# A change to a kernel

A Trainium2 kernel in raw Bass. Each change is traced through the code before it is run; then its result is given, and at the end why.

## The inputs

From the reference program:

~~~python
D_MODEL = 1024
BATCH = 1
SEQ = 512
DEPTH = 2
GRID_W = 64
CTX_LEN = 256
N_MIXERS = 4
HEAD_DIM = 64
ROPE_THETA = 10000.0
Q_BLOCK = 128
NORM_EPS = 1e-6
NEG_INF = -1e30
DA_HEADS = D_MODEL // (2 * HEAD_DIM)
DA_V_DIM = 2 * HEAD_DIM
SWA_HEADS = D_MODEL // HEAD_DIM
SWA_KV_HEADS = 4
SWA_WINDOW = 128
GA_HEADS = D_MODEL // HEAD_DIM
GA_KV_HEADS = 4
NA_HEADS = D_MODEL // HEAD_DIM
NA_ROWS = 8
NA_COLS = 16
N_GROUPS = 4
EXPERTS_PER_GROUP = 8
N_EXPERTS = N_GROUPS * EXPERTS_PER_GROUP
TOP_K = 2
D_EXPERT = D_MODEL // 2
MOE_BLOCK = 128
DEPTH_2 = 1
N_MIX_HEADS = D_MODEL // HEAD_DIM
HEADS_PER_MIXER = N_MIX_HEADS // 4
GROUP_WIDTH = HEADS_PER_MIXER * HEAD_DIM
MOBA_BLOCK = 256
MOBA_TOPK = 3
MLA_Q_RANK = D_MODEL // 4
MLA_KV_RANK = D_MODEL // 8
MLA_NOPE = HEAD_DIM
MLA_ROPE = HEAD_DIM // 2
MLA_V = HEAD_DIM
DILATED_BRANCHES = ((128, 1), (512, 4), (2048, 16))
SWA_KV_HEADS_2 = 2
SWA_KV_WIDTH = SWA_KV_HEADS_2 * HEAD_DIM
D_FF = 4 * D_MODEL
EPS = 1e-6
NEG = -1e30
def setup_inputs(seed=0):
    out = dict(first_inputs(seed))
    for name, value in second_inputs(seed + 1).items():
        if name != "x":
            out[name + "_2"] = value
    return out
def setup_inputs(seed=0):
    import zlib
    import numpy as np
    out = dict(_drawn_inputs(seed))
    spreads = {}
    factors = {'norm1_g': 5.55,
     'norm2_g': 3.397,
     'a_subln_g': 3.884,
     'b_sink': 8.0,
     'moe_router_g_b': 4.532,
     'moe_router_e_b': 7.262,
     'attn_norm_g_2': 2.968,
     'moba_q_g_2': 8.0,
     'moba_k_g_2': 8.0,
     'mla_qlat_g_2': 8.0,
     'mla_kvlat_g_2': 6.88,
     'mla_q_g_2': 8.0,
     'mla_k_g_2': 8.0,
     'dil_q_g_2': 8.0,
     'dil_k_g_2': 8.0,
     'swa_q_g_2': 8.0,
     'swa_k_g_2': 8.0,
     'group_out_g_2': 3.757,
     'mlp_norm_g_2': 3.669,
     'swa_sinks_2': 64.0}
    for name, (base, spread) in spreads.items():
        noise = np.random.default_rng([zlib.crc32(name.encode()), seed]).standard_normal(out[name].shape)
        drawn = base * np.exp(spread * noise) if base else spread * noise
        out[name] = jnp.asarray(drawn.astype(out[name].dtype))
    for name, factor in factors.items():
        out[name] = (out[name] * factor).astype(out[name].dtype)
    return out
~~~

## The kernel

This version passes the check below. Parts that the changes do not touch are left out, as marked.

~~~python
import math
from contextlib import ExitStack
import numpy as np
import concourse.bass as bass
from concourse import mybir
F32 = mybir.dt.float32
I32 = mybir.dt.int32
ALU = mybir.AluOpType
ACT = mybir.ActivationFunctionType
AX = mybir.AxisListType
P = 128
D = 1024
KD = D // P
SEQ, CTX = 512, 256
TX, TC = SEQ // P, CTX // P
NT = TX + TC
HD = 64
NH = D // HD
HALVES = (slice(0, HD), slice(HD, P))
NCHUNK = 512
# ... lines 21 to 35 left out
    both = np.stack([np.concatenate([cos, cos], -1), np.concatenate([-sin, sin], -1)])
# ... lines 37 to 75 left out
    rows = np.arange(NT * P).reshape(NT, P).T
# ... lines 77 to 110 left out
def rsqrt_mean(v, link, out, std, ss, tmp, scale, std_ready=None, gain=1.0):
# ... lines 112 to 129 left out
    heads, width = src.shape[1], src.shape[2]
    pairs = width // (2 * half)
    link(nc.vector.tensor_tensor(out, src, middle(cos, heads), ALU.mult))
    for side in range(2):
# ... lines 134 to 147 left out
    first = KD * SUMMED_GROUPS[0]
# ... lines 149 to 158 left out
def enter_layer_0(nc, e, h_t, q_t, k_t, v, row, stored, next_loads):
    columns = (4, 0, 1, 2, 3, 5)
    groups, width = MOD_GROUPS, 4 * NCHUNK
# ... lines 162 to 170 left out
    after = [range(due[x - 1] if x else KD, due[x]) for x in range(n_spots)]
# ... lines 172 to 176 left out
    ring, w_ring = 3, 2
    ahead = 4
    stats = [slice(0, 4), slice(4, NT)]
    with Phase(nc, "qkv0") as ph:
# ... lines 181 to 188 left out
        mul = ph.sb("mul", [P, 2, KD])
        eps = ph.sb("eps", [P, 1])
        ss, std, rstd, tmp = (ph.sb(x, [P, NT]) for x in ("ss", "std", "rstd", "tmp"))
        w = ph.sb("w", [P, w_ring, KD, NCHUNK])
        rope = ph.sb("rope", [P, 2, SEQ])
        both = ph.sb("both", [P, halves])
# ... lines 195 to 214 left out
        def block_of(i, side, half):
            if i < pairs:
                t, _, one, two = heads_of_pair(i)
                return t[:, (one, two)[side], half * halves:(half + 1) * halves]
            n0 = NCHUNK + 2 * P * side
            return v[:, i - pairs + blocks * half, n0:n0 + 2 * P]
        def weights_of(i, side, k0):
            if i >= pairs:
                return w[:, 1, k0:k0 + 4, 2 * P * side:2 * P * (side + 1)]
            n0 = (i % 2 + 2 * side) * P
# ... lines 225 to 233 left out
        x_in = [ph.sem(f"x_in{t}") for t in range(NT // 2)]
# ... lines 235 to 242 left out
        def _(sp):
            w_view = e["a_w_qkv"][0].rearrange("(k p) n -> p k n", p=P)
            def load_slice(z):
# ... lines 246 to 255 left out
                if g == 0:
                    u, side = k // 2, k % 2
                    n0 = side * D + u * 2 * P
# ... lines 259 to 261 left out
                n0 = g % 3 * width
                sp.dma_start(mod_w[:, mod_slot(z), :], src[:, k, n0:n0 + width]).then_inc(
                    mod_in[mod_slot(z)], 16)
            def load_bias(g):
                if g >= 2:
                    sp.wait_ge(s["rows_done"], g - 1)
                for j in range(4):
                    n0 = g % 3 * width + j * NCHUNK
# ... lines 270 to 290 left out
            def store_rows(g):
                sp.wait_ge(s["rows_done"], g + 1)
                of = 1 if g in SUMMED_GROUPS else 2
                for j in range(4):
                    n0 = g * width + j * NCHUNK
# ... lines 296 to 343 left out
        def _(pe):
# ... lines 345 to 460 left out
            def product(i, x):
                a, b = PRODUCTS[x]
                columns = weights_of(i, a // 2, 4 * (a % 2)) if a < 4 else weight_sum(i, a - 4)
# ... lines 464 to 520 left out
        def _(dve):
# ... lines 522 to 565 left out
                v_.tensor_scalar(x_hat[:, t % 2, :], e["res"][:, t, :], rstd[:, t:t + 1], None,
                                 ALU.mult).then_inc(s["hat_done"], 1)
            def inverse_roots(part):
                cols = stats[part]
# ... lines 570 to 656 left out
            def rotate(i):
                t, _, one, two = heads_of_pair(i)
# ... lines 659 to 695 left out
        def _(act):
# ... lines 697 to 705 left out
            def root(part):
                cols = stats[part]
# ... lines 708 to 774 left out
        ss, root, part = (ph.sb(x, [P, 8]) for x in ("ss", "root", "part"))
# ... lines 776 to 987 left out
def window_attention(nc, e, q_t, k_t, v, o_t, sinks, masks, tables_in, p, next_loads):
# ... lines 989 to 1007 left out
    first = [0]
    for parts in batches:
        first.append(first[-1] + len(parts))
    with Phase(nc, "swa") as ph:
# ... lines 1012 to 1016 left out
        sq, n_g, add = (ph.sb(x, [P, D]) for x in ("sq", "n_g", "add"))
# ... lines 1018 to 1110 left out
        def _(dve):
# ... lines 1112 to 1142 left out
            def add_products(i, c):
# ... lines 1144 to 1149 left out
                cols = slice(c * NCHUNK, (c + 1) * NCHUNK)
                dst = e["res"][:, TC + i, cols]
                v_.tensor_tensor(p["part"], acc[:], p["gate"][:, cols], ALU.mult).then_inc(s["taken"], 1)
                dve.wait_ge(s["taken"], j + 1)
                v_.tensor_tensor(dst, dst, p["part"], ALU.add).then_inc(s["added"], 1)
# ... lines 1155 to 1165 left out
            link(v_.scalar_tensor_tensor(p["mul"][:], p["mul"][:], 1.0, n_g[:], ALU.add, ALU.mult))
# ... lines 1167 to 1218 left out
def finish_out_1(nc, e, o_t, q_t, k_t, logits, ring, p):
    last = TX - 1
    with Phase(nc, "out1") as ph:
        n_rstd, n_tmp = ph.sb("n_rstd", [P, TX]), ph.sb("n_tmp", [P, TX])
# ... lines 1223 to 1282 left out
        def _(dve):
# ... lines 1284 to 1292 left out
            def add_products(c):
                cols = slice(c * NCHUNK, (c + 1) * NCHUNK)
                dst = e["res"][:, TC + last, cols]
                dve.wait_ge(s["mm_done"], c + 1)
                link(v.tensor_tensor(p["part"], acc[c][:], p["gate"][:, cols], ALU.mult))
                v.tensor_tensor(dst, dst, p["part"], ALU.add).then_inc(s["added"], 1)
# ... lines 1299 to 1302 left out
            some, one = slice(0, last), slice(last, TX)
# ... lines 1304 to 1319 left out
        def _(act):
# ... lines 1321 to 1327 left out
            def square(c):
                cols = slice(c * NCHUNK, (c + 1) * NCHUNK)
# ... lines 1330 to 1344 left out
def load_out_weights(sp, w_dram, w, loaded, first=0):
    view = w_dram.rearrange("(k p) n -> p k n", p=P)
    for c in range(2):
        for half in range(2):
# ... lines 1349 to 1353 left out
def project_out(nc, e, name, o, tiles, heads, gain, gain_scale, w_dram, gate, norm_gain, shift_scale,
# ... lines 1355 to 1357 left out
    with Phase(nc, name) as ph:
# ... lines 1359 to 1367 left out
        first = 1 if ready else 0
        place = ready["order"] if quarter else range(nt)
        o_t = None if gain is None else ph.sb("o_t", [P, 2, KD, P])
        gates = ph.sb("gates", [P, len(vecs), D]) if vecs else None
# ... lines 1372 to 1375 left out
        ss, std, rstd, tmp = (ph.sb(x, [P, nt, hh]) for x in ("ss", "std", "rstd", "tmp"))
        n_ss, n_std, n_rstd, n_tmp = (ph.sb(x, [P, nt]) for x in ("n_ss", "n_std", "n_rstd", "n_tmp"))
        part = ph.sb("part", [P, NCHUNK])
        n_g = ph.sb("n_g", [P, D])
        mul, add = (ph.sb(x, [P, len(vecs), D]) if vecs else None for x in ("mul", "add"))
# ... lines 1381 to 1398 left out
        side = lambda t: 0 if t >= TC else 1
# ... lines 1400 to 1446 left out
        def _(act):
# ... lines 1448 to 1465 left out
            def copy_o(i):
                for half in range(2):
# ... lines 1468 to 1470 left out
                    nc.scalar.copy(o_t[:, i % 2, 4 * half:4 * half + 4, :],
                                   tp[half][:]).then_inc(s["tp_read"], 1)
            def copy_h(i):
                for half in range(2):
# ... lines 1475 to 1481 left out
                    nc.scalar.copy(dst, n_tp[half][:]).then_inc(s["n_tp_read"], 1)
            def square_and_root(i):
                act.wait_ge(s["added"], 2 * i + 2)
                nc.scalar.activation(n_sq[:], e["res"][:, tiles[i], :], ACT.Square,
                                     accum_out=n_ss[:, i:i + 1]).then_inc(s["n_sq_done"], 1)
# ... lines 1487 to 1508 left out
        def _(dve):
# ... lines 1510 to 1535 left out
            def add_products(i):
                for c in range(2):
# ... lines 1538 to 1540 left out
                    cols = slice(c * NCHUNK, (c + 1) * NCHUNK)
                    dst = e["res"][:, tiles[i], cols]
# ... lines 1543 to 1550 left out
            def normalise_tile(i):
                t = tiles[i]
                dve.wait_ge(s["n_sq_done"], i + 1)
                one = slice(i, i + 1)
# ... lines 1555 to 1561 left out
                if not vecs:
                    v.scalar_tensor_tensor(out, e["res"][:, t, :], n_rstd[:, one], n_g[:], ALU.mult,
                                           ALU.mult).then_inc(s["h_done"], 1)
# ... lines 1565 to 1571 left out
                v.tensor_tensor(out, out, add_by_k[side(t)], ALU.add).then_inc(s["h_done"], 1)
# ... lines 1573 to 1594 left out
        def _(pe):
            def turn_o(i):
                pe.wait_ge(s["o_done"], i + 1)
                for half in range(2):
                    if i >= 1:
                        pe.wait_ge(s["tp_read"], 2 * i - 1 + half)
# ... lines 1601 to 1605 left out
            def products(i, c):
                if gain is not None:
                    pe.wait_ge(s["tp_read"], 2 * i + 2)
# ... lines 1609 to 1619 left out
            def turn_h(i):
                pe.wait_ge(s["h_done"], i + 1)
                for half in range(2):
                    if i >= 1:
                        pe.wait_ge(s["n_tp_read"], 2 * i - 1 + half)
# ... lines 1625 to 1629 left out
            def route_tile(i):
# ... lines 1631 to 1634 left out
                pe.wait_ge(s["n_tp_read"], 2 * i + 2)
# ... lines 1636 to 1661 left out
def route(nc, e, layer, tiles, logits, r, ring):
    nt = len(tiles)
    with Phase(nc, f"route{layer}") as ph:
        before, lanes, rowid, half, rev = (e[x] for x in ("before", "lanes", "rowid", "half", "rev"))
# ... lines 1666 to 1668 left out
        both = ph.sb("both", [P, nt + 1, NE])
# ... lines 1670 to 1675 left out
        spare = ph.ps("spare", [P, P])
# ... lines 1677 to 1755 left out
RING = 3
ROOT_GUESS = float(0x5f3759df)
def weight_ring(nc, layer, early_down):
    sems = lambda name: [nc.alloc_semaphore(f"moe{layer}_{name}{b}") for b in range(RING)]
    one = lambda name: nc.alloc_semaphore(f"moe{layer}_{name}")
# ... lines 1761 to 1767 stand in the diff
        nc.sbuf_tensor(f"moe{ring['layer']}_{name}{b}", shape, F32, side="right"))
def add_first_slot(nc, ring):
    for name in ("wg", "wu", "wd"):
# ... lines 1771 to 1775 left out
def add_last_results(nc, ring):
    for name, shape, dt in (("y", [P, NCHUNK], F32), ("hit", [P, P], F32), ("share", [P, 1], F32),
                            ("y_idx", [P, 1], I32)):
        ring[name] = ring["second"].enter_context(
            nc.sbuf_tensor(f"moe{ring['layer']}_last_{name}", shape, dt, side="right"))
def add_other_slots(nc, ring):
# ... lines 1782 to 1786 left out
    ring["xg"] = [ring["scope"].enter_context(
        nc.sbuf_tensor(f"moe{ring['layer']}_xg{b}", [P, D // 2], F32, side="right")) for b in range(2)]
def gather_tokens(nc, e, ring, b, places, last_token):
    token_halves = e["h_dram"].rearrange("r (h d) -> (r h) d", h=2)
    nc.gpsimd.indirect_dma_start(
        ring["xg"][b][:], None, token_halves, bass.IndirectOffsetOnAxis(ap=places, axis=0),
        bounds_check=last_token, oob_is_err=False).then_inc(ring["x_in"][b], 16)
# ... lines 1794 to 1796 left out
def next_chunks(ring, widths):
    parts = [ring["wg"][0], ring["wu"][0], ring["wd"][0], ring["wg"][2], ring["wu"][2]]
    return [flat(part)[:, 0:KD * n].rearrange("p (k n) -> p k n", k=KD)
# ... lines 1800 to 1808 stand in the diff
    rows = e["y_dram"].rearrange("r (h d) -> (r h) d", h=2)
    nc.gpsimd.indirect_dma_start(
        rows, bass.IndirectOffsetOnAxis(ap=ring["y_idx"][:], axis=0), ring["y"][:], None,
        bounds_check=rows.shape[0] - 1, oob_is_err=False).then_inc(ring["last_out"], 16)
def load_expert(sp, e, ring, b, x):
    load_gate(sp, e, ring["layer"], ring, b, x)
    load_up(sp, e, ring["layer"], ring, b, x)
    load_down(sp, e, ring["layer"], ring, b, x)
def load_gate(sp, e, layer, ring, b, x):
    rows = e["moe_w_gate"][layer].rearrange("x (p c k) n -> x p (c k n)", c=2, k=4)
    src = rows[x] if isinstance(x, int) else rows[bass.ds(x, 1)].rearrange("o p n -> (o p) n")
    sp.dma_start(ring["wg"][b][:].rearrange("p c k n -> p (c k n)"), src).then_inc(ring["g_in"][b], 16)
def load_up(sp, e, layer, ring, b, x):
    rows = e["moe_w_up"][layer].rearrange("x (p c k) n -> x p (c k n)", c=2, k=4)
    src = rows[x] if isinstance(x, int) else rows[bass.ds(x, 1)].rearrange("o p n -> (o p) n")
    sp.dma_start(ring["wu"][b][:].rearrange("p c k n -> p (c k n)"), src).then_inc(ring["u_in"][b], 16)
def load_down(sp, e, layer, ring, b, x):
# ... lines 1826 to 1831 stand in the diff
    sp.dma_start(next_chunks(ring, widths)[c], part).then_inc(ring["next_in"][c], 16)
def enter_1_loads(e, ring, sp):
    (mul, add), (gates, rest) = ([x[:, i] for i in range(2)] for x in next_vectors(ring))
    sp.dma_start(rest[:, 0, :], bcast_rows(e["norm1_g"][1])).then_inc(ring["vec_in"][0], 16)
    for x in range(2):
        shift, scale = norm_vectors(e, 1, 0)(x)
        sp.dma_start(mul[:, x, :], bcast_rows(scale)).then_inc(ring["vec_in"][x], 16)
# ... lines 1839 to 1843 left out
def while_left(eng, nx, n, one):
# ... lines 1845 to 1848 left out
def experts(nc, e, layer, tiles, r, ring, head, next_loads):
# ... lines 1850 to 1852 left out
    last = NE - 1
    extra_slot, extra_fill = [2, 0], [last // RING + 1, last // RING + 2]
    last_slot, last_fill = last % RING, last // RING + 1
# ... lines 1856 to 1858 left out
    with Phase(nc, f"moe{layer}") as ph:
        wg, wu, wd = ring["wg"], ring["wu"], ring["wd"]
        xg, x_in = ring["xg"], ring["x_in"]
# ... lines 1862 to 1874 left out
        first, more = (ph.sb(x, [P, 2, nt]) for x in ("first", "more"))
# ... lines 1876 to 1886 left out
        down = [ph.ps(f"down{b}", [P, NCHUNK]) for b in range(2)]
        x_slots = h_tp[:, 2:4, 0:nx]
        x_idx_l, xg_l, xg_t_l = ph.sb("x_idx_l", [P, 1], I32), ring["y"], ph.sb("xg_t_l", [P, 4, 2, TB])
# ... lines 1890 to 1900 stand in the diff
        block = ph.block()
# ... lines 1902 to 1907 left out
        def _(sp):
            def refill(done, b, x):
                sp.wait_ge(s["gated"], done)
                load_gate(sp, e, layer, ring, b, x)
# ... lines 1912 to 1918 stand in the diff
            load_down(sp, e, layer, ring, held, held)
# ... lines 1920 to 1927 left out
                    refill(last - 1 + 2 * i2 + b, extra_slot[b], x)
# ... lines 1929 to 1934 stand in the diff
            next_loads(e, ring, sp)
        @block.gpsimd
        def _(pool):
# ... lines 1938 to 1945 left out
            def gather_last():
                nc.gpsimd.tensor_copy(x_idx_l[:], r["index"][:, 0, last:last + 1]).then_inc(
                    s["idx_l_done"], 1)
                pool.wait_ge(s["idx_l_done"], 1)
# ... lines 1950 to 1992 left out
            pool.sem_inc(s["landed"], 1)
            pool.wait_ge(y_out[1], 16 * (NE // 2 - 1 + (n + 1) // 2))
            pool.sem_inc(s["landed"], 1)
            pool.wait_ge(x_in[0], 16 * (NE // 2 + 1 + (n + 1) // 2))
            pool.wait_ge(x_in[1], 16 * (NE // 2 + (n + 1) // 2))
            pool.wait_ge(x_in_l, 16)
            pool.sem_inc(s["landed"], 1)
        @block.tensor
        def _(pe):
# ... lines 2002 to 2005 left out
            def turn_last():
# ... lines 2007 to 2010 left out
                tr.then_inc(s["turned_l"], 1)
# ... lines 2012 to 2020 left out
            def collect_extra():
                pe.wait_ge(s["x_tables_done"], 2)
                pe.wait_ge(s["read_h"], 2)
                for j in range(2 * nt):
                    a, i = j // nt, j % nt
                    for side in range(2):
                        mm = nc.tensor.matmul(x_slots[HALVES[side]], lane[:, a, i, :],
# ... lines 2028 to 2030 left out
            def one_block(i, b, turn, spare, z, fill, collected=True, turned_last=True):
                pe.wait_ge(ring["g_in"][z], 16 * fill)
                pe.wait_ge(s["read_x"], i + 1)
                if spare:
                    pe.wait_ge(s["hid_done"], i - 1)
                expand(gate, wg[z], b, s["gated"], xg_t[b])
                pe.wait_ge(ring["u_in"][z], 16 * fill)
                expand(up, wu[z], b, s["upped"], xg_t[b])
                pe.wait_ge(x_in[1 - b], 16 * (turn + 1 + b))
                if turned_last:
# ... lines 2041 to 2047 stand in the diff
                for k in range(2):
                    tr = nc.tensor.transpose(h_tp[:, k, :], hid[:, k:HF:2], e["ident"][:])
                tr.then_inc(s["turned_h"], 1)
                pe.wait_ge(ring["d_in"][z], 16 * fill)
# ... lines 2052 to 2059 stand in the diff
                                                  start=(k, h) == (0, 0), stop=(k, h) == (1, 1))
                mm.then_inc(s["downed"], 1)
            busy_array(nc, e, down[1], 16)
            pe.wait_ge(x_in[0], 16)
# ... lines 2064 to 2080 left out
            pe.wait_ge(s["read_l"], 1)
            pe.wait_ge(s["hid_done"], i)
            pe.wait_ge(ring["g_in"][last_slot], 16 * last_fill)
# ... lines 2084 to 2093 stand in the diff
                act.wait_ge(s["turned_x"], i + 1)
                nc.scalar.copy(xg_t[b][:].rearrange("p k c n -> p k (c n)"), x_tp[:]).then_inc(
                    s["read_x"], 1)
            def one_block(i, b, spare, more=True):
                act.wait_ge(s["gated"], i + 1)
                if spare:
# ... lines 2100 to 2108 left out
            for i in range(last):
                one_block(i, i % 2, i >= 1)
                if i == 2:
                    act.wait_ge(s["turned_l"], 1)
                    nc.scalar.copy(xg_t_l[:].rearrange("p k c n -> p k (c n)"), x_tp[:]).then_inc(
                        s["read_l"], 1)
# ... lines 2115 to 2117 left out
                for j in range(2):
                    one_block(last + 2 * i2 + j, (last + j) % 2, True)
# ... lines 2120 to 2126 stand in the diff
        def _(dve):
            v = nc.vector
            link = Chain(dve, s["x_step"])
            def token_weights():
                group, one = chosen[:, 0], chosen[:, 1]
                link(v.tensor_reduce(group, r["tg"][:], AX.X, ALU.add))
                link(v.reciprocal(group, group))
                link(v.tensor_scalar(one, r["gap"][:], 1.0, None, ALU.add))
                link(v.reciprocal(one, one))
                link(v.tensor_tensor(r["weight"][:, 0, 0:nt], one, group, ALU.mult))
# ... lines 2137 to 2145 left out
                link(v.tensor_tensor(ring["share"][:], own[:, 0], own[:, 1], ALU.add))
            def last_hits():
                link(v.tensor_copy(token[:, 0:1], r["index"][:, 0, last:last + 1]))
                link(v.tensor_tensor(token[:, 0:1], token[:, 0:1], e["half"][:], ALU.subtract))
                link(v.tensor_scalar(token[:, 0:1], token[:, 0:1], BIG, 0.5, ALU.add, ALU.mult))
                link(v.tensor_scalar(token[:, 0:1], token[:, 0:1], float(-head * P), None, ALU.add))
                v.tensor_scalar(ring["hit"][:], iota, token[:, 0:1], None, ALU.is_equal).then_inc(
# ... lines 2153 to 2208 left out
            def one_block(i, b, spare):
# ... lines 2210 to 2220 left out
                dve.wait_ge(s["downed"], i + 1)
                if spare:
                    dve.wait_ge(s["y_free"], i - 1)
                nc.vector.tensor_copy(y[b][:], down[b][:]).then_inc(s["y_done"], 1)
# ... lines 2225 to 2244 left out
            link(v.reciprocal(sig[:], sig[:]))
            link(v.tensor_tensor(sig[:], sig[:], gate[b][:, 0:HF], ALU.mult))
# ... lines 2247 to 2265 stand in the diff
    return lambda v: (mod_part(e, layer, part)(v), mod_part(e, layer, part + 1)(v))
def routing_tables(nc, stack, scope, layer, nt):
# ... lines 2268 to 2275 left out
def layer_0(nc, e, stack):
# ... lines 2277 to 2281 left out
    with sb("a_buffer", [P, NT * D], F32) as buffer:
        h_t = buffer[:].rearrange("p (k n) -> p k n", k=KD)
        o = buffer[:].rearrange("p (t d) -> p t d", t=NT)
        with sb("a_q", [P, 8, NT * P], F32) as q_t, sb("a_k", [P, 8, NT * P], F32) as k_t, \
# ... lines 2286 to 2289 left out
            def lam_load(sp):
                sp.dma_start(lam_v[:].rearrange("p a d -> p (a d)"),
                             e["a_lam"][0].rearrange("a d -> (a d)").partition_broadcast(P)).then_inc(
# ... lines 2293 to 2314 left out
def enter_layer_1(nc, e, r, ring, h_t, q_t, k_t, v_t, next_loads):
    tiles = [*range(TC, NT), *range(TC)]
    items = [(i, c) for i, t in enumerate(tiles) for c in ([0, 1, 2] if t >= TC else [2])]
    first = [next(j for j, it in enumerate(items) if it[0] == i) for i in range(NT)] + [len(items)]
    side = lambda t: 0 if t >= TC else 1
    with Phase(nc, "qkv1") as ph:
        w = next_chunks(ring, [NCHUNK] * 3)
        (mul, add), (gates, rest) = ([x[:, i] for i in range(2)] for x in next_vectors(ring))
# ... lines 2323 to 2326 left out
        ys = ph.sb("ys", [P, 2, D])
        h, sq = (ph.sb(x, [P, D]) for x in ("h", "sq"))
        eps = ph.sb("eps", [P, 1])
        ss, std, rstd, tmp = (ph.sb(x, [P, NT]) for x in ("ss", "std", "rstd", "tmp"))
# ... lines 2331 to 2341 left out
        def _(sp):
# ... lines 2343 to 2346 left out
            sp.wait_ge(ring["last_out"], 16)
            sp.dma_start(ys[:], src[tiles[1]]).then_inc(s["y_in"], 16)
            sp.dma_start(gates[:, 0, :], bcast_rows(mod_part(e, 0, 5)(0))).then_inc(s["gates_in"], 16)
            load_chunk(sp, ring, e["b_w_qkv"][0], [NCHUNK] * 3, 2)
            sp.dma_start(gates[:, 1, :], bcast_rows(mod_part(e, 0, 5)(1))).then_inc(s["gates_c_in"], 16)
            for i in range(2, NT):
                sp.wait_ge(s["combined"], i - 1)
                sp.dma_start(ys[:], src[tiles[i]]).then_inc(s["y_in"], 16)
            next_loads(sp)
        @block.scalar
        def _(act):
# ... lines 2358 to 2360 left out
                nc.scalar.activation(sq[:], e["res"][:, tiles[i], :], ACT.Square,
                                     accum_out=ss[:, i:i + 1]).then_inc(s["sq_done"], 1)
# ... lines 2363 to 2365 left out
            def copy_h(i):
                t = tiles[i]
                for half in range(2):
                    act.wait_ge(s["n_tp_done"], 2 * i + half + 1)
                    nc.scalar.copy(h_t[:, 4 * half:4 * half + 4, t * P:(t + 1) * P],
                                   n_tp[half][:]).then_inc(s["n_tp_read"], 1)
            def copy_heads(j):
# ... lines 2373 to 2378 left out
                else:
                    cols = slice((t - TC) * P, (t - TC + 1) * P)
                    nc.scalar.activation(q_t[:, 4 * c:4 * c + 4, cols], tp[j % 2][:], ACT.Copy,
                                         scale=-0.125).then_inc(s["tp_read"], 1)
# ... lines 2383 to 2395 left out
        def _(dve):
# ... lines 2397 to 2399 left out
            def combine(i):
# ... lines 2401 to 2405 left out
                link(v.tensor_tensor(a, a, gates[:, side(t), :], ALU.mult))
                v.tensor_tensor(res, res, a, ALU.add).then_inc(s["combined"], 1)
            def norm(i):
                t, one = tiles[i], slice(i, i + 1)
                x = side(t)
                if i in (0, TX):
                    dve.wait_ge(ring["vec_in"][x], 16 * (3 - x))
                    link(v.scalar_tensor_tensor(mul[:, x, :], mul[:, x, :], 1.0, g, ALU.add, ALU.mult))
                dve.wait_ge(s["sq_done"], i + 1)
                rsqrt_mean(v, link, rstd[:, one], std[:, one], ss[:, one], tmp[:, one], 1.0 / D,
# ... lines 2416 to 2424 stand in the diff
                dve.wait_ge(s["mm_done"], j + 1)
# ... lines 2426 to 2428 left out
                src = acc[j % 3][:].rearrange("p (h d) -> p h d", d=HD)
# ... lines 2430 to 2436 left out
                one, keys = twice[:, :, 0, :], src[:, 0:4, :]
# ... lines 2438 to 2442 left out
                v.tensor_copy(v_t[:, t, :], acc[j % 3][:, 4 * HD:8 * HD]).then_inc(s["acc_read"], 1)
            norm(0)
            for i in range(NT):
                mine = list(range(first[i], first[i + 1]))
                if i == 0:
                    dve.wait_ge(s["gates_in"], 16)
# ... lines 2449 to 2459 left out
                    rotate(j)
# ... lines 2461 to 2468 stand in the diff
                        k = 4 * half + q
# ... lines 2470 to 2472 left out
            def turn_heads_of(j):
                pe.wait_ge(s["acc_read"], j + 1)
                if j >= 2:
                    pe.wait_ge(s["tp_read"], j - 1)
# ... lines 2477 to 2484 left out
            for j, (i, c) in enumerate(items):
# ... lines 2486 to 2496 stand in the diff
                if j == first[i + 1] - 1 and i + 1 < NT:
# ... lines 2498 to 2555 left out
def enter_block_2(nc, e, r, ring, buffer, hh, mq, mk, mv, m_gains, m_line):
    chunks = [(n0, min(NCHUNK, QKV2 - n0)) for n0 in range(0, QKV2, NCHUNK)]
    n_chunks = len(chunks)
    ys = buffer[:, 0:2 * D].rearrange("p (a d) -> p a d", a=2)
    h, gates = buffer[:, 2 * D:3 * D], buffer[:, 3 * D:4 * D]
    with Phase(nc, "in2") as ph:
# ... lines 2562 to 2566 left out
        n_ss, n_std, n_rstd, n_tmp = (ph.sb(x, [P, 2, TX]) for x in ("n_ss", "n_std", "n_rstd", "n_tmp"))
        ss, std, rstd, tmp = (ph.sb(x, [P, TX, 24]) for x in ("ss", "std", "rstd", "tmp"))
# ... lines 2569 to 2602 left out
        def _(sp):
# ... lines 2604 to 2606 left out
            sp.wait_ge(ring["last_out"], 16)
            sp.dma_start(ys, src[TC + 1]).then_inc(s["y_in"], 16)
            sp.dma_start(gates, bcast_rows(mod_part(e, 1, 5)(0))).then_inc(s["gates_in"], 16)
# ... lines 2610 to 2623 left out
            for i in range(2, TX):
                sp.wait_ge(s["combined"], i - 1)
                sp.dma_start(ys, src[TC + i]).then_inc(s["y_in"], 16)
        @block.scalar
        def _(act):
# ... lines 2629 to 2670 left out
            def copy_hh(i, c):
                n0, width = chunks[c]
                j = i * n_chunks + c
                act.wait_ge(s["mm_done"], j + 1)
                nc.scalar.copy(hh[:, i, n0:n0 + width], acc[j % 3][:, 0:width]).then_inc(s["hh_read"], 1)
# ... lines 2676 to 2715 left out
        def _(dve):
# ... lines 2717 to 2727 left out
            def inverse_root(kind, i):
                z, one = (0 if kind == "final" else 1), slice(i, i + 1)
                dve.wait_ge(s["n_sq_done"], n_place[kind, i] + 1)
                rsqrt_mean(v, link, n_rstd[:, z, one], n_std[:, z, one], n_ss[:, z, one],
                           n_tmp[:, z, one], 1.0 / D,
                           lambda: dve.wait_ge(s["std_done"], roots[kind, i]))
            def first_norms():
                res, first, second = e["res"][:, TC, :], n_rstd[:, 0, 0:1], n_ss[:, 1, 0:1]
                v.tensor_tensor(h, res, gf, ALU.mult).then_inc(s["gained"], 1)
                inverse_root("final", 0)
                dve.wait_ge(s["n_sq_done"], n_place["norm", 0] + 1)
                link(v.tensor_scalar(second, second, first, first, ALU.mult, ALU.mult))
# ... lines 2740 to 2746 stand in the diff
                inverse_root("final", i)
                v.scalar_tensor_tensor(res, res, n_rstd[:, 0, one], gf, ALU.mult,
# ... lines 2749 to 2752 left out
                v.scalar_tensor_tensor(h, res, n_rstd[:, 1, one], g, ALU.mult,
                                       ALU.mult).then_inc(s["h_done"], 1)
# ... lines 2755 to 2791 left out
            def keys_and_values(i):
# ... lines 2793 to 2797 left out
                v.tensor_copy(mv[:, i, :, :], both[:, :, HD:P]).then_inc(s["kv_read"], 1)
# ... lines 2799 to 2813 left out
            dve.wait_ge(s["gates_in"], 16)
# ... lines 2815 to 2828 left out
                if 2 <= i < TX:
                    mla_scaled(i - 2)
# ... lines 2831 to 2838 stand in the diff
                        k = 4 * half + q
                        tr = nc.tensor.transpose(tp[half][:, q, :], h[:, k * P:(k + 1) * P],
                                                 e["ident"][:])
                    tr.then_inc(s["tp_done"], 1)
            def products(i, c):
                n0, width = chunks[c]
# ... lines 2845 to 2855 stand in the diff
                mm.then_inc(s["mm_done"], 1)
            def turn_latents(i):
# ... lines 2858 to 2907 left out
def turn_heads(nc, e, hh, mq, mk, q_t, k_t, gains, line, next_loads):
    with Phase(nc, "turn2") as ph:
        left = slice(2, TX)
        sq = ph.sb("sq", [P, 2, TX - 2, 4, QK])
        ss, std, rstd, tms = (ph.sb(x, [P, 2, TX - 2, 4]) for x in ("ss", "std", "rstd", "tms"))
# ... lines 2913 to 2956 left out
        def _(dve):
# ... lines 2958 to 2960 left out
            for c in range(2):
                v.tensor_copy(dk[:, :, c:4:2, :], heads_of(hh[:, :, 2208:2336], HD)).then_inc(
# ... lines 2963 to 2995 left out
def causal_attention(nc, e, q_t, k_t, hh, mv, o, sinks, masks, sinks_in, masks_in, gain, next_loads):
# ... lines 2997 to 3014 left out
    first = [0]
    for parts in batches:
        first.append(first[-1] + len(parts))
    with Phase(nc, "att2") as ph:
# ... lines 3019 to 3024 left out
        ss, root, part = (ph.sb(x, [P, 4]) for x in ("ss", "root", "part"))
# ... lines 3026 to 3082 left out
        def _(dve):
# ... lines 3084 to 3104 left out
            def finish(x):
# ... lines 3106 to 3111 left out
                v.tensor_tensor(dst, out[x % 2][:], inner(tot, HD), ALU.mult).then_inc(
# ... lines 3113 to 3182 left out
MLP_GROUPS = 8
SIDE = FF // 2
# ... lines 3185 to 3191 left out
def load_step(sp, e, w, loaded, n):
    part = w[mlp_slot(n)]
    for side in range(2):
        if n < UP_STEPS:
            n0 = side * SIDE + n * 2 * P
# ... lines 3197 to 3211 left out
def mlp(nc, e, h, w, buffer, loaded):
    pairs = 2 * UP_STEPS
    last = MLP_GROUPS - 1
    half = SEQ // 2
    with Phase(nc, "mlp") as ph:
# ... lines 3217 to 3227 left out
        down = lambda d: (d // MLP_GROUPS, d % MLP_GROUPS)
        bank = lambda q, x: acc[(x + 7 * q) % 8]
# ... lines 3230 to 3238 left out
        def _(sp):
# ... lines 3240 to 3243 left out
            for q in range(2):
                for x, (t, c) in enumerate([(q, 0), (q + 2, 1), (q, 1), (q + 2, 0)]):
                    cols = slice(c * NCHUNK, (c + 1) * NCHUNK)
# ... lines 3247 to 3531 left out
    e["res"] = nc.alloc_sbuf_tensor("res", [P, NT, D], F32).ap()
# ... lines 3533 to 3571 left out
~~~

## The check

Each version is built for the chip and then run in the instruction-level simulator with its race detector on. The run must end, and the outputs must be finite and agree with the reference within bounds. A version can fail by a data race, a semaphore race, a deadlock, NaN or inf, wrong values, a read of memory that it has not written, or a refusal by the build. The simulator fills memory that was never written with NaN and refuses most reads of bytes that still belong to an earlier tile.

## Change 1, to the kernel above

~~~diff
--- before.py
+++ after.py
@@ -1761,7 +1761,8 @@
     return dict(first=ExitStack(), second=ExitStack(), scope=ExitStack(), layer=layer, early_down=early_down, wg={}, wu={},
                 wd={}, g_in=sems("g_in"), u_in=sems("u_in"), d_in=sems("d_in"),
                 next_in=[one(f"next_in{c}") for c in range(5)], vec_in=[one(f"vec_in{x}") for x in range(2)],
-                x_in=[one(f"x_in{b}") for b in range(2)], last_out=one("last_out"))
+                x_in=[one(f"x_in{b}") for b in range(2)], last_out=one("last_out"),
+                tail_in=one("tail_in"))
 def add_part(nc, ring, scope, name, b):
     shape = [P, FE // P, D] if name == "wd" else [P, 2, 4, FE]
     ring[name][b] = ring[scope].enter_context(
@@ -1800,9 +1801,9 @@
             for part, n in zip(parts, widths)]
 def next_vectors(ring):
     return [flat(ring[name][2]).rearrange("p (v x d) -> p v x d", v=2, x=2) for name in ("wg", "wu")]
-def last_part(nc, ring, out):
+def last_part(nc, ring, y, out):
     for half in range(2):
-        mm = nc.tensor.matmul(out[half], ring["hit"][HALVES[half], :], ring["y"][HALVES[half], :],
+        mm = nc.tensor.matmul(out[half], ring["hit"][HALVES[half], :], y[HALVES[half], :],
                               start=True, stop=True)
     return mm
 def scatter_last(nc, e, ring):
@@ -1826,6 +1827,11 @@
     rows = e["moe_w_down"][layer].rearrange("x (p h k) n -> x p (h k n)", h=2, k=2)
     src = rows[x] if isinstance(x, int) else rows[bass.ds(x, 1)].rearrange("o p n -> (o p) n")
     sp.dma_start(ring["wd"][b][:].rearrange("p a n -> p (a n)"), src).then_inc(ring["d_in"][b], 16)
+def load_down_in_halves(sp, e, layer, ring, b, x):
+    rows = e["moe_w_down"][layer].rearrange("x (p h k) n -> x p h (k n)", h=2, k=2)
+    for half, landed in enumerate((ring["d_in"][b], ring["tail_in"])):
+        part = ring["wd"][b][:, 2 * half:2 * half + 2, :]
+        sp.dma_start(part.rearrange("p a n -> p (a n)"), rows[x][:, half]).then_inc(landed, 16)
 def load_chunk(sp, ring, w, widths, c):
     n0 = sum(widths[:c])
     part = w.rearrange("(k p) n -> p k n", p=P)[:, :, n0:n0 + widths[c]]
@@ -1890,11 +1896,12 @@
         root_table = ph.sb("root_table", [P, 1])
         hits, token = ph.sb("hits", [P, 2, nt]), ph.sb("token", [P, 1])
         tail = flat(ring["wd"][2]).rearrange("p (v d) -> p v d", v=4)
-        ys, gates, gated_share = tail[:, 0:2, :], tail[:, 2, :], tail[:, 3, :]
+        ys, gates = tail[:, 0:2, :], tail[:, 2, :]
+        gates_by_half, gated_y = tail[:, 3, 0:NCHUNK], tail[:, 3, NCHUNK:]
         part = [gate[0][:], up[0][:]]
         names = ("y_free idx_done turned_x read_x gated upped expd hid_done indexed landed "
                  "turned_h read_h downed y_done step x_step x_tables_done x_slots_done x_read x_ready "
-                 "idx_l_done turned_l read_l hits_done y_l_done part_done gates_in ys_in")
+                 "idx_l_done turned_l read_l hits_done y_l_done gated_done part_done gates_in ys_in")
         s = {x: ph.sem(x) for x in names.split()}
         x_in_l = nc.alloc_semaphore(f"moe{layer}_x_in_l")
         y_out = [nc.alloc_semaphore(f"moe{layer}_y_out{b}") for b in range(2)]
@@ -1912,7 +1919,10 @@
                 sp.wait_ge(s["upped"], done)
                 load_up(sp, e, layer, ring, b, x)
                 sp.wait_ge(s["downed"], done)
-                load_down(sp, e, layer, ring, b, x)
+                if isinstance(x, int) and x == last:
+                    load_down_in_halves(sp, e, layer, ring, b, x)
+                else:
+                    load_down(sp, e, layer, ring, b, x)
             for b in range(2):
                 sp.wait_ge(x_in[b], 16)
             held = 1 if ring["early_down"] else 2
@@ -1929,6 +1939,10 @@
             while_left(sp, nx, n, two_extra)
             sp.wait_ge(s["downed"], last + (n + 1) // 2 * 2)
             sp.dma_start(gates, bcast_rows(mod_part(e, layer, 5)(0))).then_inc(s["gates_in"], 16)
+            for half in range(2):
+                columns = mod_part(e, layer, 5)(0)[half * NCHUNK:(half + 1) * NCHUNK]
+                sp.dma_start(gates_by_half[HALVES[half], :], columns.partition_broadcast(HD)).then_inc(
+                    s["gates_in"], 16)
             sp.wait_ge(s["landed"], 2)
             rows = e["y_dram"].rearrange("(a t p) d -> t p a d", a=2, p=P)
             sp.dma_start(ys, rows[head]).then_inc(s["ys_in"], 16)
@@ -2041,7 +2055,7 @@
                     pe.wait_ge(s["read_l"], 1)
                 turn_x(1 - b)
                 contract(i, b, spare, z, fill, collected)
-            def contract(i, b, spare, z, fill, collected):
+            def contract(i, b, spare, z, fill, collected, by_halves=False):
                 pe.wait_ge(s["hid_done"], i + 1)
                 if collected:
                     pe.wait_ge(s["x_read"], 1)
@@ -2052,8 +2066,10 @@
                 pe.wait_ge(s["read_h"], i + 1)
                 if spare:
                     pe.wait_ge(s["y_done"], i - 1)
-                for k in range(2):
-                    for h in range(2):
+                for h in range(2):
+                    if h and by_halves:
+                        pe.wait_ge(ring["tail_in"], 16)
+                    for k in range(2):
                         for c in range(2):
                             mm = nc.tensor.matmul(down[b][halves[c], :], hid_t[:, k, h, :],
                                                   wd[z][:, 2 * h + k, c * NCHUNK:(c + 1) * NCHUNK],
@@ -2084,10 +2100,10 @@
             expand(gate, wg[last_slot], b, s["gated"], xg_t_l)
             pe.wait_ge(ring["u_in"][last_slot], 16 * last_fill)
             expand(up, wu[last_slot], b, s["upped"], xg_t_l)
-            contract(i, b, True, last_slot, last_fill, True)
+            contract(i, b, True, last_slot, last_fill, True, True)
             pe.wait_ge(s["hits_done"], 1)
-            pe.wait_ge(s["y_l_done"], 1)
-            last_part(nc, ring, part).then_inc(s["part_done"], 1)
+            pe.wait_ge(s["gated_done"], 1)
+            last_part(nc, ring, gated_y, part).then_inc(s["part_done"], 1)
         @block.scalar
         def _(act):
             def read_x(i, b):
@@ -2120,7 +2136,7 @@
             while_left(act, nx, n, two_extra)
             i = last + (n + 1) // 2 * 2
             one_block(i, last % 2, True, False)
-            act.wait_ge(s["downed"], i + 1)
+            act.wait_ge(s["gated_done"], 1)
             nc.scalar.copy(ring["y"][:], down[last % 2][:]).then_inc(s["y_l_done"], 1)
             nc.scalar.activation(root_table[:], e["half"], ACT.Sqrt)
         @block.vector
@@ -2247,19 +2263,20 @@
             dve.wait_ge(s["upped"], i + 1)
             v.tensor_tensor(hid[:], sig[:], up[b][:, 0:HF], ALU.mult).then_inc(s["hid_done"], 1)
             res, one = e["res"][:, head, :], slice(head_tile, head_tile + 1)
-            dve.wait_ge(s["gates_in"], 16)
-            link(v.tensor_scalar(gated_share, gates, ring["share"][:], None, ALU.mult))
+            dve.wait_ge(s["gates_in"], 48)
             dve.wait_ge(s["ys_in"], 16)
             link(v.tensor_scalar(ys[:, 0, :], ys[:, 0, :], r["weight"][:, 0, one], None, ALU.mult))
             link(v.scalar_tensor_tensor(ys[:, 0, :], ys[:, 1, :], r["weight"][:, 1, one], ys[:, 0, :],
                                         ALU.mult, ALU.add))
             link(v.tensor_tensor(ys[:, 0, :], ys[:, 0, :], gates, ALU.mult))
             link(v.tensor_tensor(res, res, ys[:, 0, :], ALU.add))
+            dve.wait_ge(s["downed"], i + 1)
+            v.tensor_tensor(gated_y, down[b][:], gates_by_half, ALU.mult).then_inc(s["gated_done"], 1)
             dve.wait_ge(s["part_done"], 1)
             for half in range(2):
                 cols = slice(half * NCHUNK, (half + 1) * NCHUNK)
-                link(v.tensor_tensor(ys[:, 0, cols], part[half], gated_share[:, cols], ALU.mult))
-                link(v.tensor_tensor(res[:, cols], res[:, cols], ys[:, 0, cols], ALU.add))
+                link(v.scalar_tensor_tensor(res[:, cols], part[half], ring["share"][:], res[:, cols], ALU.mult,
+                                            ALU.add))
 def mod_part(e, layer, part):
     return lambda v: e["mod_dram"][v, (layer * 6 + part) * D:(layer * 6 + part + 1) * D]
 def norm_vectors(e, layer, part):
@@ -2416,9 +2433,12 @@
                            lambda: dve.wait_ge(s["std_done"], i + 1))
                 if i:
                     dve.wait_ge(s["n_tp_done"], 2 * i)
-                link(v.scalar_tensor_tensor(h[:], e["res"][:, t, :], rstd[:, one],
-                                            mul[:, side(t), :], ALU.mult, ALU.mult))
-                v.tensor_tensor(h[:], h[:], add[:, side(t), :], ALU.add).then_inc(s["h_done"], 1)
+                width = D if i else NCHUNK
+                for n0 in range(0, D, width):
+                    cols = slice(n0, n0 + width)
+                    link(v.scalar_tensor_tensor(h[:, cols], e["res"][:, t, cols], rstd[:, one],
+                                                mul[:, x, cols], ALU.mult, ALU.mult))
+                    v.tensor_tensor(h[:, cols], h[:, cols], add[:, x, cols], ALU.add).then_inc(s["h_done"], 1)
             def rotate(j):
                 i, c = items[j]
                 t = tiles[i]
@@ -2461,8 +2481,8 @@
         @block.tensor
         def _(pe):
             def turn_h(i):
-                pe.wait_ge(s["h_done"], i + 1)
                 for half in range(2):
+                    pe.wait_ge(s["h_done"], i + 2 if i else 1 + half)
                     if i >= 1:
                         pe.wait_ge(s["n_tp_read"], 2 * i - 1 + half)
                     for q in range(4):
@@ -2486,11 +2506,13 @@
                 t = tiles[i]
                 if i == 0:
                     pe.wait_ge(ring["next_in"][c], 16)
-                if j == first[i]:
+                if j == first[i] and i:
                     pe.wait_ge(s["n_tp_read"], 2 * i + 2)
                 if j >= 3:
                     pe.wait_ge(s["acc_read"], j - 2)
                 for k in range(KD):
+                    if j == 0 and k % 4 == 0:
+                        pe.wait_ge(s["n_tp_read"], 1 + k // 4)
                     mm = nc.tensor.matmul(acc[j % 3][:], h_t[:, k, t * P:(t + 1) * P], w[c][:, k, :],
                                           start=(k == 0), stop=(k == KD - 1))
                 mm.then_inc(s["mm_done"], 1)
@@ -2740,7 +2762,10 @@
                 dve.sem_inc(s["second_ready"], 1)
                 inverse_root("norm", 0)
                 link(v.tensor_tensor(n_rstd[:, 1, 0:1], n_rstd[:, 1, 0:1], first, ALU.mult))
-                v.scalar_tensor_tensor(h, h, n_rstd[:, 1, 0:1], g, ALU.mult, ALU.mult).then_inc(s["h_done"], 1)
+                for half in range(2):
+                    cols = slice(half * NCHUNK, (half + 1) * NCHUNK)
+                    v.scalar_tensor_tensor(h[:, cols], h[:, cols], n_rstd[:, 1, 0:1], g[:, cols], ALU.mult,
+                                           ALU.mult).then_inc(s["h_done"], 1)
                 v.scalar_tensor_tensor(res, res, first, gf, ALU.mult, ALU.mult).then_inc(s["finaled"], 1)
             def norms(i):
                 res, one = e["res"][:, TC + i, :], slice(i, i + 1)
@@ -2831,8 +2856,8 @@
         @block.tensor
         def _(pe):
             def turn_h(i):
-                pe.wait_ge(s["h_done"], i + 1)
                 for half in range(2):
+                    pe.wait_ge(s["h_done"], i + 2 if i else 1 + half)
                     if i >= 1:
                         pe.wait_ge(s["tp_read"], 2 * i - 1 + half)
                     for q in range(4):
@@ -2845,11 +2870,13 @@
                 j = i * n_chunks + c
                 if i == 0:
                     pe.wait_ge(loaded[c], 16)
-                if c == 0:
+                if c == 0 and i:
                     pe.wait_ge(s["tp_read"], 2 * i + 2)
                 if j >= 3:
                     pe.wait_ge(s["hh_read"], j - 2)
                 for k in range(KD):
+                    if j == 0 and k % 4 == 0:
+                        pe.wait_ge(s["tp_read"], 1 + k // 4)
                     mm = nc.tensor.matmul(acc[j % 3][:, 0:width], h_tile[:, k, :],
                                           w[c][:, k, :], start=(k == 0),
                                           stop=(k == KD - 1))
~~~

### Trace

1. Hunks in order.
- weight_ring: new semaphore `tail_in`, one per ring.
- last_part: takes the moving operand as argument `y`.
- load_down_in_halves: two DMAs into `wd[b]`, signalling `d_in[b]` and `tail_in`.
- experts setup: `gated_share` is replaced by `gates_by_half` and `gated_y`, the two halves of `tail[:, 3]`; new semaphore `gated_done`.
- refill: splits the load when `x == last`.
- SP tail: two more DMAs on `gates_in`.
- contract: loop order h, k, c, with a `tail_in` wait before h=1 when `by_halves`.
- PE end: waits `gated_done` and multiplies `gated_y`.
- ACT end: waits `gated_done` instead of `downed`.
- DVE end: `gates_in` 48, product into `gated_y`, fused addition into `res`.
- qkv1 and in2: the first `h` tile is produced, turned and consumed in halves.

2. Down load. NE = 32, so last = 31, `last_slot` = 31 % 3 = 1, `last_fill` = 11. The old row layout is `(p h k) n -> p (h k n)`; the new one keeps h apart. Half 0 fills `wd[1][:, 0:2, :]` and half 1 fills `wd[1][:, 2:4, :]`, each 2·1024 contiguous floats per partition. contract reads index `2 * h + k`: 0 and 1 for h=0, 2 and 3 for h=1. The split therefore matches the reads. `d_in[1]` still gets 16 per fill, reaching 176 = 16·11. Both DMAs follow `sp.wait_ge(s["downed"], done)`, so the slot's earlier readers have finished.

3. Could `tail_in` stay at 0? It is raised only when refill receives the Python integer 31. The calls inside refill's loop are partly left out. Extra blocks use `extra_slot = [2, 0]`, with `x` apparently a runtime value that fails the `isinstance` test. Expert 31 lies beyond the first three slots, so refill is the routine for it. The wait asks for 16, which one DMA supplies.

4. Accumulation order. The sequence of (k, h) becomes (0,0), (1,0), (0,1), (1,1). `start=(k, h) == (0, 0)` still marks the first matmul, and `stop` the last. The two c outputs occupy partitions 0–63 and 64–127. Does one c clear the other's partial sum? The Trainium skill's PSUM page says a first matmul clears flags per bank and 32-partition quadrant, and these quadrants are disjoint. The wait between h=0 and h=1 leaves the partial sums in place.

5. Gate DMAs. `tail` lies in `wd[2]`. SP first waits `downed >= last + (n + 1) // 2 * 2`, which covers every contraction before the final one, and the final one uses slot 1. Thus `wd[2]` has no reader left. The three DMAs write `tail[:, 2]`, then `tail[0:64, 3, 0:512]`, then `tail[64:128, 3, 0:512]`: disjoint. They add 48 in total and DVE waits 48, the full sum, so no partial completion can pass the wait. `columns` is a 512-element slice of a one-dimensional mod row, broadcast over 64 partitions, in the manner of `partition_broadcast(P)` in `lam_load`.

6. Values. `down[b]` row 64·c + token holds columns c·512 onward. `gates_by_half` at partitions 64·c holds the same columns of the gate. `gated_y` is therefore y times gate per column. The hit matmul places tokens on rows, and `share` is one scalar per destination row. Old: part · (gate · share) + res. New: (hitᵀ(y · gate)) · share + res. These agree up to rounding. `gates` itself is still multiplied into `ys[:, 0, :]` for the other experts' results.

7. Operand legality. `gated_y` has one PSUM input (`down[b]`) and one SBUF input. The `scalar_tensor_tensor` takes `part[half]` from PSUM, `share` as a [P,1] scalar and `res` from SBUF: one PSUM tensor. Start partitions are all 0. The PE operands `hit[HALVES[half], :]` and `gated_y[HALVES[half], :]` share partitions; 512 fp32 columns fill one bank.

8. PSUM conflicts at the end. DVE reads `down[b]` after `downed >= i + 1`. ACT copies `down[last % 2]` only after `gated_done`, so DVE and ACT reads of that bank do not coincide. ACT lost its direct `downed` wait; `gated_done` comes from an instruction placed behind `dve.wait_ge(s["downed"], i + 1)`, which gives the same order. PE then writes `gate[0]` and `up[0]`. Were these still being read? The last block uses index 31 % 2 = 1, and PE already passed `pe.wait_ge(s["hid_done"], i)`, DVE's final use of the previous even block's banks; the exponent that ACT takes precedes DVE's use of it. Different banks from `down[1]`, so ACT's copy may overlap.

9. Does dropping PE's `y_l_done` wait expose `ring["y"]`? PE no longer reads it there. Its earlier read as `xg_l` ended with `turned_l`, which ACT waited at i == 2. The scatter's call is left out; ACT's copy into `ring["y"]` still raises `y_l_done`. No cycle: DVE waits PE's `downed`, PE waits DVE's `gated_done`, DVE waits `part_done`.

10. DVE hazards. The `res` addition is linked before `gated_y`, and each final fused operation handles disjoint columns. `gated_y` is read only by PE behind `gated_done`.

11. qkv1. For i = 0 width = 512, two trips, so `h_done` goes 1, 2; norm(1) gives 3, norm(5) gives 7. PE waits 1 and 2 for tile 0, then i + 2: 3 for tile 1, 7 for tile 5. Transposes of half 0 read columns 0–511 only, written by the first trip. `x = side(t)` is defined at the top of norm. Tile 1 overwrites `h` after `n_tp_done >= 2`.

12. Products of qkv1, j = 0: k = 0 waits `n_tp_read >= 1`, k = 4 waits 2. copy_h writes `h_t[:, 4 * half:4 * half + 4, ...]` in half order before each increment. Items 1 and 2 follow on the same engine; item 3 (i = 1) waits 4. Nothing uncovered.

13. in2. first_norms raises `h_done` to 1 and 2, norms(i) to i + 2; turn_h waits 1, 2, then i + 2. `h` and `g` are sliced alike. products(0, 0) waits `tp_read` 1 then 2; the copy into `h_tile` is left out, but `pe.wait_ge(s["tp_read"], 2 * i - 1 + half)` shows one increment per half in that order. ACT's square of the gained `h` ends before the in-place product, through `n_sq_done`.

14. Weighing. Every changed count meets its wait, and no bank or byte is reached unordered in the printed lines. Residual risk sits in left-out waiters on `h_done`, and other callers of `last_part`. The riskiest new access is ACT's copy of `down` beside DVE's read of it, closed by `act.wait_ge(s["gated_done"], 1)`. The forecast is a pass.

Verdict before the run: it passes the check (chance of passing: 86 in 100).

### Result

The version passed the check. It also gave the right result on a Trainium2 chip.

## Why change 1 passed

A near version failed with a data race:

~~~text
PsumBankConflict: PSUM bank conflict (core 0): DVE READ(moe0_down1) and the earlier Activation READ(moe0_down1) both use PSUM bank 7, partitions 0-31, and nothing orders them: the earlier instruction is Activation instruction #455 and engine DVE is only synchronized with Activation instructions through #454.
Prior Instruction I-8523 : ACT TensorCopy wait:S[moe0_downed]>=R[Activation_tmp_8513] out=[dt.float32@moe0_last_y_set:[[512, 128], [1, 512]]] in=[dt.float32@moe0_down1_set:[[512, 128], [1, 512]]]  update:S[moe0_y_l_done]++1
[cut]
~~~

From that version to this one:

~~~diff
--- before.py
+++ after.py
@@ -2137,5 +2137,5 @@
             i = last + (n + 1) // 2 * 2
             one_block(i, last % 2, True, False)
-            act.wait_ge(s["downed"], i + 1)
+            act.wait_ge(s["gated_done"], 1)
             nc.scalar.copy(ring["y"][:], down[last % 2][:]).then_inc(s["y_l_done"], 1)
             nc.scalar.activation(root_table[:], e["half"], ACT.Sqrt)
~~~

The easiest place to break was the end of the experts phase, where two engines now read the PSUM bank `down[last % 2]`. The change gives DVE a new read, `v.tensor_tensor(gated_y, down[b][:], gates_by_half, ALU.mult)`, while ACT keeps its copy, `nc.scalar.copy(ring["y"][:], down[last % 2][:])`. Both follow the same contraction.

The near version differs only in ACT's wait, `act.wait_ge(s["downed"], i + 1)`. There both reads were released by PE's `downed` and nothing ordered one against the other. The message names the pair: a DVE read of moe0_down1 and the earlier Activation read of it, bank 7, partitions 0-31. The prior instruction, I-8523, waits on moe0_downed and raises moe0_y_l_done.

The rule stands in the message and on the Trainium skill's PSUM page: two engines on one bank and quadrant collide, reads against reads included.

Here `act.wait_ge(s["gated_done"], 1)` orders them, because `gated_done` is raised by DVE's reading instruction on completion. The `downed` order is kept through `dve.wait_ge(s["downed"], i + 1)`. In the kernel before the change DVE multiplied `part[half]` and its printed tail did not read `down[b]` after the last block, so ACT's wait on `downed` sufficed.

The trace in hindsight. The forecast was right. Step 8 decided it: it names the DVE and ACT reads of one bank and the `gated_done` wait that separates them, and step 14 picks that pair as the riskiest.

Step 14's "ACT's copy of `down` beside DVE's read of it" is loose wording, but the closing line is right.

Steps resting on left-out lines include 3 (refill's callers, and `x` "apparently a runtime value"), 8 (the exponent's place), 9 (the scatter's call), and 13 (the copy into `h_tile`, the square through `n_sq_done`). The pass settles for the simulator that `tail_in` is met, that the 48 on `gates_in` arrives, and that the halved `h_done` counts meet their waits; the chip run gave the right result too.

To carry over. When a change gives a second engine a read of a PSUM bank that another engine already reads after the same producer, check that one read waits on the other's completion; a shared wait on the producer does not order them.
